# A change to a kernel

A Trainium2 kernel in Tile. Each change is traced through the code before it is run; then its result is given, and at the end why.

## The inputs

From the reference program:

~~~python
D_MODEL = 1024
BATCH = 1
SEQ = 256
DEPTH = 2
N_HEADS = 16
HEAD_DIM = 64
ATTN_DIM = N_HEADS * HEAD_DIM
ROT_DIM = HEAD_DIM // 4
ROPE_THETA = 500000.0
D_FF = 2816
FFN_RESIDUAL_WEIGHT = 0.5
N_A_LAYERS = DEPTH // 2
N_B_LAYERS = DEPTH - N_A_LAYERS
DILATION_PAIRS = ((128, 1), (512, 4), (2048, 16))
MOBA_BLOCK = 256
MOBA_TOPK = 3
MOBA_Q_CHUNK = 32
RMS_EPS = 1e-6
kernel_name = 'hybrid_dilated_moba_yoco'
_drawn_inputs = setup_inputs
def setup_inputs(seed: int = 0) -> dict:
    key = jax.random.key(seed)
    ks = jax.random.split(key, 18)
    f32 = jnp.float32
    def w(k, shape, fan_in):
        return jax.random.normal(k, shape, f32) * (fan_in ** -0.5)
    def gain(k, shape):
        return 1.0 + 0.02 * jax.random.normal(k, shape, f32)
    return {
        'x': jax.random.normal(ks[0], (BATCH, SEQ, D_MODEL), f32),
        'ffn1_norm': gain(ks[1], (DEPTH, D_MODEL)),
        'ffn1_w_gate': w(ks[2], (DEPTH, D_MODEL, D_FF), D_MODEL),
        'ffn1_w_up': w(ks[3], (DEPTH, D_MODEL, D_FF), D_MODEL),
        'ffn1_w_down': w(ks[4], (DEPTH, D_FF, D_MODEL), D_FF),
        'mix_norm': gain(ks[5], (DEPTH, D_MODEL)),
        'ffn2_norm': gain(ks[6], (DEPTH, D_MODEL)),
        'ffn2_w_gate': w(ks[7], (DEPTH, D_MODEL, D_FF), D_MODEL),
        'ffn2_w_up': w(ks[8], (DEPTH, D_MODEL, D_FF), D_MODEL),
        'ffn2_w_down': w(ks[9], (DEPTH, D_FF, D_MODEL), D_FF),
        'a_w_qkv': w(ks[10], (N_A_LAYERS, D_MODEL, 3 * ATTN_DIM), D_MODEL),
        'a_w_o': w(ks[11], (N_A_LAYERS, ATTN_DIM, D_MODEL), ATTN_DIM),
        'kv_norm': gain(ks[12], (D_MODEL,)),
        'kv_w': w(ks[13], (D_MODEL, 2 * ATTN_DIM), D_MODEL),
        'b_w_q': w(ks[14], (N_B_LAYERS, D_MODEL, ATTN_DIM), D_MODEL),
        'b_w_o': w(ks[15], (N_B_LAYERS, ATTN_DIM, D_MODEL), ATTN_DIM),
        'final_norm': gain(ks[16], (D_MODEL,)),
    }
def setup_inputs(seed=0):
    import zlib
    import numpy as np
    out = dict(_drawn_inputs(seed))
    spreads = {}
    factors = {'ffn1_norm': 4.464,
     'mix_norm': 6.527,
     'ffn2_norm': 5.076,
     'kv_norm': 8.0,
     'final_norm': 2.859}
    for name, (base, spread) in spreads.items():
        noise = np.random.default_rng([zlib.crc32(name.encode()), seed]).standard_normal(out[name].shape)
        drawn = base * np.exp(spread * noise) if base else spread * noise
        out[name] = __import__('jax').numpy.asarray(drawn.astype(out[name].dtype))
    for name, factor in factors.items():
        out[name] = (out[name] * factor).astype(out[name].dtype)
    return out
~~~

## The kernel

This version passes the check below. Lines that stand in the diff are not repeated here, as marked.

~~~python
from contextlib import ExitStack
import numpy as np
import concourse.bass as bass
import concourse.tile as tile
from concourse import mybir
from concourse.masks import make_identity
from concourse._compat import with_exitstack
F32 = mybir.dt.float32
F32R = mybir.dt.float32r
AF = mybir.ActivationFunctionType
ALU = mybir.AluOpType
P = 128
S = 256
NT = S // P
D = 1024
KD = D // P
F = 2816
KF = F // P
H = 16
DH = 64
HG = 4
NG = H // HG
ROT = 16
HALF = ROT // 2
LEAD = 4
EPS = 1e-6
SCALE = DH ** -0.5
BIG = 1e30
GAINS = [("ffn1_norm", 0), ("mix_norm", 0), ("ffn2_norm", 0), ("kv_norm", None),
         ("ffn1_norm", 1), ("mix_norm", 1), ("ffn2_norm", 1)]
def shape_constants():
    inv = np.float32(500000.0) ** (-np.arange(HALF, dtype=np.float32) / np.float32(HALF))
    ang = np.arange(S, dtype=np.float32)[:, None] * inv.astype(np.float32)[None, :]
    cos, sin = np.cos(ang).astype(np.float32), np.sin(ang).astype(np.float32)
    rot = np.zeros((NT, P, 2, ROT), np.float32)
    for t in range(NT):
        c, s = cos[t * P:(t + 1) * P], sin[t * P:(t + 1) * P]
        rot[t, :, 0] = np.concatenate([c, c], axis=1)
        rot[t, :, 1] = np.concatenate([-s, s], axis=1)
    diff = np.arange(S)[:, None] - np.arange(S)[None, :]
    causal = diff >= 0
    count = np.zeros((S, S), np.float32)
    for window, dil in ((128, 1), (512, 4), (2048, 16)):
        count += causal & (diff <= window) & (diff % dil == 0)
    masks = np.zeros((2, P, 3 * P), np.float32)
    for i, c in enumerate((count, causal.astype(np.float32))):
        with np.errstate(divide="ignore"):
            m = np.where(c > 0, np.log(np.maximum(c, 1)) / SCALE, -BIG).astype(np.float32)
        masks[i, :, :P] = m[:P, :P]
        masks[i, :, P:] = m[P:]
    return rot, masks
@with_exitstack
def trunk(ctx: ExitStack, tc: tile.TileContext, a: dict, out: bass.AP):
    nc = tc.nc
    PS = bass.MemoryType.PSUM
    const = ctx.enter_context(tc.tile_pool(name="const", bufs=1))
    rawp = ctx.enter_context(tc.tile_pool(name="rawp", bufs=4))
    wp = ctx.enter_context(tc.tile_pool(name="wp", bufs=8))
    xp = ctx.enter_context(tc.tile_pool(name="xp", bufs=1))
    ap_ = ctx.enter_context(tc.tile_pool(name="ap", bufs=22))
    ep = ctx.enter_context(tc.tile_pool(name="ep", bufs=5))
    pp = ctx.enter_context(tc.tile_pool(name="pp", bufs=2))
    sp = ctx.enter_context(tc.tile_pool(name="sp", bufs=4))
    accp = ctx.enter_context(tc.tile_pool(name="accp", bufs=5, space=PS))
    trp = ctx.enter_context(tc.tile_pool(name="trp", bufs=3, space=PS))
    def atile(shape, dt=F32, name="a"):
        return ap_.tile(shape, dt, tag="a", name=name)
    def acc(name):
        return accp.tile([P, 512], F32, tag="acc", name=name)
    def flat(ap):
        return ap.rearrange("p c n -> p (c n)")
    def parts_of(hi, lo, src, scale=1.0, later=None):
        def rest():
            if isinstance(scale, float):
                nc.vector.tensor_sub(lo, src, hi.bitcast(F32))
            else:
                nc.vector.scalar_tensor_tensor(lo, src, scale, hi.bitcast(F32), op0=ALU.mult, op1=ALU.subtract)
        nc.scalar.activation(hi, src, AF.Copy, scale=scale)
        (later or (lambda call: call()))(rest)
    def etile(name, dt=F32):
# ... lines 81 to 87 stand in the diff
    fill = const.tile([P, 512], BF16, name="fill")
    nc.vector.memset(fill, 1.0)
    busy = trt("busy")
    for i in range(11):
        nc.tensor.matmul(busy, fill[:, :P], fill, start=True, stop=True)
    mean = const.tile([P, 1], F32, name="mean")
    nc.vector.memset(mean, 1.0 / D)
    ones = const.tile([P, P], F32, name="ones")
    nc.vector.memset(ones, 1.0)
    expo = const.tile([P, 1], F32, name="expo")
    nc.vector.memset(expo, -0.5)
    def table(func, after):
        scrap = sp.tile([P, 1], F32, tag="scrap", name="scrap")
        nc.scalar.activation(scrap, after, func, scale=0.0)
    table(AF.Silu, expo)
    ident = const.tile([P, P], F32, name="ident")
# ... lines 104 to 114 stand in the diff
            nc.sync.dma_start(raw if dst is None else raw[:, :, dst], src)
        return pieces_of(name, raw, k, n)
    def pieces_of(name, raw, k, n):
        pieces = []
        for j in range(0, k, 1024 // n):
            kk = min(1024 // n, k - j)
            wh = wp.tile([P, kk, n], F32R, tag="wh", name=f"wh_{name}_{j}")
            wl = wp.tile([P, kk, n], F32R, tag="wl", name=f"wl_{name}_{j}")
            r = raw[:, j:j + kk, :]
            nc.scalar.activation(wh, r, AF.Copy)
            nc.vector.tensor_sub(wl, r, wh.bitcast(F32))
            for i in range(kk):
                pieces.append((wh[:, i, :], wl[:, i, :]))
        return pieces
    def opening(wg, wu, before):
        raws = [rawp.tile([P, KD, S], F32, tag="raw", name=f"raw_{n}0") for n in "gu"]
        for k in range(0, KD, 2):
            before(k)
            pieces = []
            part = slice(k % 4, k % 4 + 2)
            if k % 4 == 0:
                tiles = [[wp.tile([P, 4, S], F32R, tag=tag, name=f"{tag}_{n}0_{k}") for tag in ("wh", "wl")] for n in "gu"]
            for w, raw, (wh, wl) in zip((wg, wu), raws, tiles):
                nc.sync.dma_start(raw[:, k:k + 2, :], rows(w, k, 2, 0, S))
                nc.scalar.activation(wh[:, part], raw[:, k:k + 2, :], AF.Copy)
                nc.vector.tensor_sub(wl[:, part], raw[:, k:k + 2, :], wh[:, part].bitcast(F32))
                pieces.append((wh, wl))
            for i in range(part.start, part.stop):
                yield [(wh[:, i, :], wl[:, i, :]) for wh, wl in pieces]
    def rows(w, k0, k, c0, n):
        return w[k0 * P:(k0 + k) * P, c0:c0 + n].rearrange("(k p) n -> p k n", p=P)
    def product(accs, xh, xl, ws, first, last):
        for ac, (wh, wl) in zip(accs, ws):
            nc.tensor.matmul(ac, xh, wh, start=first, stop=False)
        for ac, (wh, wl) in zip(accs, ws):
            nc.tensor.matmul(ac, xh, wl, start=False, stop=False)
        for ac, (wh, wl) in zip(accs, ws):
            nc.tensor.matmul(ac, xl, wh, start=False, stop=last)
    def products_t(acs, wss, xs, first, last):
        for ac, ws in zip(acs, wss):
            for i, ((wh, wl), x) in enumerate(zip(ws, xs)):
                nc.tensor.matmul(ac, wh, flat(x), start=first and i == 0, stop=False)
# ... lines 157 to 194 stand in the diff
                diag = ep.tile([P, P], F32, tag="e", name=f"diag_{self.name}_{t}")
                nc.vector.tensor_scalar_mul(diag, ident, self.col[t])
# ... lines 197 to 204 stand in the diff
        def after(self, wait, call, *args):
            self.calls.append((self.now + wait, call, args))
            self.calls.sort(key=lambda c: c[0])
        def soon(self, call):
            self.after(0.7, call)
        def run_next(self):
            at, call, args = self.calls.pop(0)
            self.now = max(self.now, at)
            call(*args)
        def run(self, steps):
            for cost in steps:
                if cost is None:
                    self.run_next()
                    continue
                self.now += cost
                while self.calls and self.calls[0][0] <= self.now:
                    self.run_next()
    class Pieces:
        def __init__(self, specs):
            self.specs, self.raws, self.parts, self.rest = specs, [], [], []
        def load(self, u):
            while len(self.raws) <= min(u, len(self.specs) - 1):
                name, k, n, srcs = self.specs[len(self.raws)]
                raw = rawp.tile([P, k, n], F32, tag="raw", name=f"raw_{name}")
                for dst, src in srcs:
                    nc.sync.dma_start(raw if dst is None else raw[:, :, dst], src)
                self.raws.append(raw)
        def split(self, i):
            end = 2 * len(self.specs)
            while len(self.parts) <= min(i, end - 1):
                m = len(self.parts)
                u, j = divmod(m, 2)
                self.load(u + 2)
                name, k, n, _ = self.specs[u]
                k //= 2
                raw = self.raws[u][:, j * k:j * k + k]
                wh, wl = [wp.tile([P, k, n], F32R, tag=tag, name=f"{tag}_{name}_{j}") for tag in ("wh", "wl")]
                nc.scalar.activation(wh, raw, AF.Copy)
                self.parts.append([(wh[:, r, :], wl[:, r, :]) for r in range(k)])
                self.rest.append(lambda wl=wl, raw=raw, wh=wh: nc.vector.tensor_sub(wl, raw, wh.bitcast(F32)))
                while len(self.rest) > (m < end - 1):
                    self.rest.pop(0)()
# ... lines 247 to 265 stand in the diff
        nc.vector.tensor_add(s, ac[:, :S], s)
        return s
    def ffn_blocks(name, wg, wu, norm, first=None, beside=()):
        blocks = []
        def both(f, pair):
            acs = [acc(f"{name}_{n}{f}") for n in "gu"]
            cols = slice(f % 2 * P, (f % 2 + 1) * P)
            products_t(acs, [[(wh[:, cols], wl[:, cols]) for wh, wl in w] for w in pair], norm.x, True, True)
            return acs
        def close(f, gate, up):
            g = joined(gate, f"{name}_g{f}")
# ... lines 277 to 283 stand in the diff
            blocks.append(x)
        done = []
        def close_all():
            if done and norm.row is None:
                norm.spread()
            for args in done:
                close(*args)
            done.clear()
        for f in range(0, KF, 2):
            if f == 0 and first is not None:
                ws = opening(wg, wu, first)
            else:
                ws = zip(*[unit(f"{name}_{n}{f}", KD, S, [(None, rows(w, 0, KD, f * P, S))])
                           for n, w in (("g", wg), ("u", wu))])
# ... lines 298 to 310 stand in the diff
                continue
            pair = list(zip(*ws))
            for call in beside[f // 2 - 1:f // 2]:
                call()
            for i in (f, f + 1):
                acs = both(i, pair)
                close_all()
                done.append((i, *acs))
        close_all()
        return blocks
    def ffn(name, layer, which, norm, after, first=None, beside=()):
        wg, wu, wd = (a[f"ffn{which}_w_{n}"][layer] for n in ("gate", "up", "down"))
# ... lines 323 to 381 stand in the diff
        sn = rot[:, t, 1:2, :].to_broadcast([P, n, ROT])
        ta = sp.tile([P, n, ROT], F32, tag="rota", name=f"ra_{name}", bufs=2)
        tb = sp.tile([P, n, ROT], F32, tag="rotb", name=f"rb_{name}", bufs=2)
        nc.vector.tensor_mul(ta, v[:, :, :ROT], cs)
        nc.vector.tensor_mul(tb[:, :, :HALF], v[:, :, HALF:ROT], sn[:, :, :HALF])
        nc.vector.tensor_mul(tb[:, :, HALF:], v[:, :, :HALF], sn[:, :, HALF:])
        nc.vector.tensor_add(v[:, :, :ROT], ta, tb)
    def attention(agenda, operands, mask, name, blocks):
        segs = [slice(t * P, t * P + (t + 1) * P) for t in range(NT)]
        owns = [slice(i * DH, (i + 1) * DH) for i in range(2)]
        sms, pTs = {}, {}
        def scores(p):
            g, b = divmod(p, HG // 2)
            (hi, lo), _ = operands(g)
            ps = [trt(f"s_{name}{p}_{i}") for i in range(2)]
            for t, seg in enumerate(segs):
                for n, (q, k) in enumerate(((hi, hi), (hi, lo), (lo, hi))):
                    for i, own in enumerate(owns):
                        nc.tensor.matmul(ps[i][:, seg], q[own, b, t, :],
                                         k[own, 2 + b].rearrange("p t n -> p (t n)")[:, :(t + 1) * P],
                                         start=n == 0, stop=n == 2)
            nm = sp.tile([P, 2, NT], F32, tag="nm", name=f"nm_{name}{p}")
            ls = sp.tile([P, 2, NT], F32, tag="ls", name=f"ls_{name}{p}")
            for i in range(2):
                sm = sms[p, i] = atile([P, 3 * P], name=f"sm_{name}{p}_{i}")
                for t, seg in enumerate(segs):
                    nc.vector.tensor_tensor_reduce(sm[:, seg], ps[i][:, seg], mask[:, seg], scale=-SCALE, scalar=3e38,
                                                   op0=ALU.add, op1=ALU.min, accum_out=nm[:, i, t:t + 1])
                agenda.after(0.7 + 0.7 * i, soften, sm, nm[:, i], ls[:, i], p >= H // 2 - 2)
        def soften(sm, nm, ls, last):
            for t, seg in enumerate(segs):
                nc.scalar.activation(sm[:, seg], sm[:, seg], AF.Exp, bias=nm[:, t:t + 1], scale=-1.0,
                                     accum_out=ls[:, t:t + 1])
            agenda.after(1.3, scale, sm, ls, nc.vector if last else nc.gpsimd)
        def scale(sm, ls, engine):
            nc.vector.reciprocal(ls, ls)
            for t, seg in enumerate(segs):
                engine.tensor_scalar(sm[:, seg], sm[:, seg], ls[:, t:t + 1], None, op0=ALU.mult)
        def turn(p, i):
            tr = trt(f"pt_{name}{p}_{i}")[:, :3 * P]
            for n in range(3):
                nc.tensor.transpose(tr[:, n * P:(n + 1) * P], sms[p, i][:, n * P:(n + 1) * P], ident)
            pT = pTs[p, i] = pp.tile([P, 2, 3 * P], F32R, tag="pT", name=f"pT_{name}{p}_{i}")
            parts_of(pT[:, 0], pT[:, 1], tr, later=agenda.soon)
        def values(p):
            g, b = divmod(p, HG // 2)
            po = acc(f"po_{name}{p}")
            s = etile(f"o_{name}{p}")
            vs = operands(g)[1]
            acs = [po[:, i * S:(i + 1) * S] for i in range(2)]
            for i, ac in enumerate(acs):
                pT = pTs[p, i]
                v0, v1 = [flat(v[:, 2 * b + i]) for v in vs]
                for n in range(2):
                    nc.tensor.matmul(ac, v0, pT[:, n, :S], start=n == 0, stop=False)
                for n in range(2):
                    nc.tensor.matmul(ac[:, P:], v1, pT[:, n, S:], start=False, stop=n == 1)
            for own, ac in zip(owns, acs):
                nc.scalar.activation(s[own], ac[DH:], AF.Copy)
            agenda.soon(lambda: close(p, s, acs))
        def close(p, s, acs):
            for own, ac in zip(owns, acs):
                nc.vector.tensor_add(s[own], ac[:DH], s[own])
            x = atile([P, 2, S], F32R, name=f"oT_{name}{p}")
            agenda.soon(lambda: parts_of(x[:, 0], x[:, 1], s, later=agenda.soon))
            agenda.after(1.5, arrived, x)
        def arrived(x):
            blocks.append(x)
            if len(blocks) == KD:
                table(AF.Silu, x[:, 0, 0:1].bitcast(F32))
        return scores, turn, values
    def mixer(name, segs, plan, wo, mask, after):
        n = HG * DH
        blocks, heads, qks, vss = [], {}, {}, {}
        specs = []
        for i, (norm, x, parts) in enumerate(segs):
            ends = [0]
            for part in parts:
                ends.append(ends[-1] + part[3])
            for k0 in range(0, KD, 4):
                specs.append((f"{''.join(part[0] for part in parts)}{name}{i}_{k0}", 4, ends[-1],
                              [(slice(at, at + c), rows(w, k0, 4, c0, c)) for at, (_, w, c0, c, _) in zip(ends, parts)]))
        base = 2 * len(specs)
        specs += [(f"{name}o_{u}", 2, D, [(None, rows(wo, 2 * u, 2, 0, D))]) for u in range(KD // 2)]
        pieces = Pieces(specs)
        agenda = Agenda()
        scores, turn, values = attention(agenda, lambda g: (qks[g], vss.get(g)), mask, name, blocks)
        def turns(p):
            for i in range(2):
                turn(p, i)
        def turn_in(g, t):
            if t == 0:
                qks[g] = [ap_.tile([P, 4, NT, P], F32R, tag=f"qk{i}", name=f"qk{i}_{name}{g}", bufs=2) for i in "hl"]
            tr = trt(f"qt_{name}{g}_{t}")
            for i, kind in enumerate("qk"):
                s = heads[kind, g, t].rearrange("p a b -> p (a b)")
                for k in range(2):
                    at = (2 * i + k) * P
                    nc.tensor.transpose(tr[:, at:at + P], s[:, k * P:(k + 1) * P], ident)
            parts_of(*[x[:, :, t, :] for x in qks[g]], tr.rearrange("p (k n) -> p k n", n=P), later=agenda.soon)
            if t == NT - 1:
                for wait, step, p in plan[g]:
                    agenda.after(wait, {"s": scores, "t": turns, "v": values}[step], p)
        def evacuate(i, t, r, ac, parts):
            at, turned = 0, []
            wide = sum(c for kind, _, _, c, _ in parts if kind != "v")
            if wide:
                rt = atile([P, wide // DH, DH], name=f"rt_{name}{i}_{t}")
                nc.scalar.activation(flat(rt), ac[:, :wide], AF.Copy, scale=r)
                agenda.soon(lambda: rotate(rt, t, f"{name}{i}_{t}"))
            for kind, _, _, c, first in parts:
                for j in range(c // n):
                    src = ac[:, at:at + n]
                    if kind == "v":
                        v = atile([P, HG, 2, DH], F32R, name=f"vs_{name}{first + j}_{t}")
                        vss.setdefault(first + j, []).append(v)
                        parts_of(v[:, :, 0], v[:, :, 1], src.rearrange("p (j d) -> p j d", d=DH), r, later=agenda.soon)
                    else:
                        heads[kind, first + j, t] = rt[:, at // DH:at // DH + HG]
                        turned.append(first + j)
                    at += n
            for g in sorted(set(turned)):
                if ("q", g, t) in heads and ("k", g, t) in heads:
                    agenda.after(3.2, turn_in, g, t)
        def projections():
            for i, (norm, x, parts) in enumerate(segs):
# ... lines 508 to 513 stand in the diff
                            yield 0.68
                        if k0 + 4 == KD:
                            if norm.col is None:
# ... lines 517 to 535 stand in the diff
    def steps(g):
        return [(3.0, "s", 2 * g), (8.0, "s", 2 * g + 1), (11.0, "t", 2 * g), (13.8, "v", 2 * g),
                (16.5, "t", 2 * g + 1), (19.3, "v", 2 * g + 1)]
    def ending(at):
        return [(at + 2.8 * i + wait, step, 4 + i) for i in range(4) for wait, step in ((0.0, "t"), (2.4, "v"))]
    mixer("a", [qk[0], v[0], qk[1], qk[2], qk[3], v[1]],
# ... lines 542 to 550 stand in the diff
    k2, v2 = [(n3, xkv, [(kind, wkv, c0 + 2 * n, 2 * n, 2)]) for kind, c0 in (("k", 0), ("v", H * DH))]
# ... lines 552 to 578 stand in the diff
        for part in parts[t][2:]:
            nc.gpsimd.tensor_tensor(v, v, part, op=ALU.add)
        r = sp.tile([P, 1], F32, tag="rmsf", name=f"rms_{t}")
        nc.gpsimd.tensor_tensor(r, v, expo, op=ALU.pow)
        nc.scalar.activation(outs[t][0], outs[t][0], AF.Copy, scale=r)
# ... lines 584 to 592 stand in the diff
    import concourse.bacc as bacc
    from concourse.bass_utils import run_bass_kernel_spmd
    nc = bacc.Bacc("TRN2", target_bir_lowering=False, num_devices=1, dynamic_dma_scratch_size=1024)
    rot, masks = shape_constants()
    x = np.asarray(inputs["x"])[0]
    xT = x.T.reshape(KD, P, S).transpose(1, 0, 2)
# ... lines 599 to 605 stand in the diff
    out = nc.dram_tensor("out_0_dram", (1, S, D), F32, kind="ExternalOutput").ap()
    with tile.TileContext(nc) as tc:
        trunk(tc, args, out)
    r = run_bass_kernel_spmd(nc, [arrays], core_ids=[0])
    return r.results[0]["out_0_dram"]
~~~

## The check

Each version is built for the chip and then run in the instruction-level simulator with its race detector on. The run must end, and the outputs must be finite and agree with the reference within bounds. A version can fail by a data race, a semaphore race, a deadlock, NaN or inf, wrong values, a read of memory that it has not written, or a refusal by the build. The simulator fills memory that was never written with NaN and refuses most reads of bytes that still belong to an earlier tile. Tile gives a tile its slot at its first write; tiles of one tag take their slots in the order in which the code first writes them, while other ready work may be reordered; a deadlock over slots is found when the kernel is built.

## Change 1, to the kernel above

~~~diff
--- before.py
+++ after.py
@@ -81,7 +81,7 @@
         return ep.tile([P, S], dt, tag="e", name=name)
     def trt(name):
         return trp.tile([P, 512], F32, tag="tr", name=name)
-    hT = const.tile([P, KD, S], F32, name="hT")
+    h = const.tile([P, NT, D], F32, name="h")
     gT = const.tile([P, len(GAINS) * KD], F32, name="gT")
     nc.scalar.dma_start(gT, a["gains"])
     BF16 = mybir.dt.bfloat16
@@ -104,11 +104,11 @@
     make_identity(nc, ident)
     rot = const.tile([P, NT, 2, ROT], F32, name="rot")
     masks = const.tile([P, 2, 3 * P], F32, name="masks")
-    gfin = const.tile([P, D], F32, name="gfin")
     def late_constants():
         nc.sync.dma_start(rot, a["rot"].rearrange("t p c n -> p t c n"))
         nc.sync.dma_start(masks, a["masks"].rearrange("i p n -> p i n"))
-        nc.sync.dma_start(gfin, a["final_norm"].rearrange("(o d) -> o d", o=1).to_broadcast([P, D]))
+    def residual():
+        nc.sync.dma_start(h, a["x"].rearrange("(t p) d -> p t d", p=P))
     def unit(name, k, n, srcs):
         raw = rawp.tile([P, k, n], F32, tag="raw", name=f"raw_{name}")
         for dst, src in srcs:
@@ -157,38 +157,45 @@
         for ac, ws in zip(acs, wss):
             for i, ((wh, wl), x) in enumerate(zip(ws, xs)):
                 nc.tensor.matmul(ac[:, :S], wl, x[:, 0, :], start=False, stop=last and i == len(ws) - 1)
-    def gain(k, gi, name, tag="x"):
+    def gain(k, gi, name, src, tag="x"):
         x = xp.tile([P, 2, S], F32R, tag=f"{tag}{k}", name=f"x_{name}_{k}")
         g = gT[:, gi * KD + k:gi * KD + k + 1]
-        parts_of(x[:, 0, :], x[:, 1, :], hT[:, k, :], g)
+        parts_of(x[:, 0, :], x[:, 1, :], src, g)
         return x
-    def by_token(xs):
-        return [[tuple(x[:, i, t * P:(t + 1) * P] for i in range(2)) for x in xs] for t in range(NT)]
+    class Rows:
+        def __init__(self, xs):
+            self.xs = xs
+        def __getitem__(self, t):
+            return [tuple(x[:, i, t * P:(t + 1) * P] for i in range(2)) for x in self.xs]
     class Norm:
-        def __init__(self, gi, name):
-            self.gi, self.name, self.x, self.col, self.row = gi, name, [], None, None
-        def block(self, k):
-            self.scale(k)
-            self.square(k)
-        def scale(self, k):
-            self.x.append(gain(k, self.gi, self.name))
-        def square(self, k):
+        def __init__(self, gi, name, also=None):
+            self.gi, self.name, self.also = gi, name, also
+            self.x, self.x2, self.col, self.row, self.late = [], [], None, None, []
+        def scale(self, k, src):
+            self.x.append(gain(k, self.gi, self.name, src))
+        def square(self, k, src):
             if k == 0:
                 self.ss = sp.tile([P, S], F32, tag="ss", name=f"ss_{self.name}", bufs=1)
-                nc.scalar.activation(self.ss, hT[:, k, :], AF.Square)
+                nc.scalar.activation(self.ss, src, AF.Square)
             else:
                 sq = etile(f"sq_{self.name}_{k}")
-                nc.scalar.activation(sq, hT[:, k, :], AF.Square)
+                nc.scalar.activation(sq, src, AF.Square)
                 nc.gpsimd.tensor_tensor(self.ss, self.ss, sq, op=ALU.add)
         def finish(self):
-            ps = trt(f"col_{self.name}")
-            for t in range(NT):
-                nc.tensor.matmul(ps[:, t:t + 1], self.ss[:, t * P:(t + 1) * P], mean, start=True, stop=True)
             v = sp.tile([P, NT], F32, tag="var", name=f"v_{self.name}")
-            nc.vector.tensor_scalar_add(v, ps[:, :NT], EPS)
+            if self.late is None:
+                nc.vector.scalar_tensor_tensor(v, self.sums[:, :, 0], EPS, self.sums[:, :, 1], op0=ALU.add, op1=ALU.add)
+            else:
+                ps = trt(f"col_{self.name}")
+                for t in range(NT):
+                    nc.tensor.matmul(ps[:, t:t + 1], self.ss[:, t * P:(t + 1) * P], mean, start=True, stop=True)
+                nc.vector.tensor_scalar_add(v, ps[:, :NT], EPS)
             r = sp.tile([P, NT], F32, tag="rms", name=f"c_{self.name}")
             nc.gpsimd.tensor_tensor(r, v, expo.to_broadcast([P, NT]), op=ALU.pow)
+            half = sp.tile([P, NT], F32, tag="half", name=f"half_{self.name}")
+            nc.vector.tensor_scalar_mul(half, r, 0.5)
             self.col = [r[:, t:t + 1] for t in range(NT)]
+            self.half = [half[:, t:t + 1] for t in range(NT)]
         def spread(self):
             ps = trt(f"row_{self.name}")[:, :S]
             for t in range(NT):
@@ -197,8 +204,33 @@
                 nc.tensor.matmul(ps[:, t * P:(t + 1) * P], ones, diag, start=True, stop=True)
             self.row = sp.tile([P, S], F32, tag="row", name=f"r_{self.name}", bufs=1)
             nc.vector.tensor_copy(self.row, ps)
-        def xs(self):
-            return by_token(self.x)
+        def part(self, t, c):
+            if not c and not t:
+                self.sums = sp.tile([P, NT, 2], F32, tag="sums", name=f"sums_{self.name}")
+            junk = atile([P, 512], name=f"sq_{self.name}_{t}{c}")
+            nc.scalar.activation(junk, h[:, t, c * 512:(c + 1) * 512], AF.Square, scale=D ** -0.5,
+                                 accum_out=self.sums[:, t, c:c + 1])
+        def turn(self, c):
+            trs = []
+            for j in range(2):
+                tr = trt(f"x_{self.name}_{c}{j}")
+                for i in range(2):
+                    k = 4 * c + 2 * j + i
+                    for t in range(NT):
+                        nc.tensor.transpose(tr[:, (2 * i + t) * P:(2 * i + t + 1) * P], h[:, t, k * P:(k + 1) * P], ident)
+                    src = tr[:, i * S:(i + 1) * S]
+                    self.scale(k, src)
+                    if self.also is not None:
+                        self.x2.append(gain(k, self.also, f"{self.name}2", src, "kx"))
+        def last(self):
+            if self.late is not None:
+                self.turn(1)
+                self.late = None
+                self.finish()
+        def done(self, t, c):
+            self.part(t, c)
+            if (t, c) == (0, 1):
+                self.turn(0)
     class Agenda:
         def __init__(self):
             self.now, self.calls = 0.0, []
@@ -247,19 +279,30 @@
         def __getitem__(self, i):
             self.split(i + LEAD)
             return self.parts[i]
-    def down_t(name, w, blocks, norm):
-        for p in range(KD // 2):
-            acs = [acc(f"dn_{name}_{2 * p + b}") for b in range(2)]
-            for k0 in range(0, KF, KD):
-                k = min(KD, KF - k0)
-                ws = unit(f"{name}_{p}_{k0}", k, S, [(None, rows(w, k0, k, p * S, S))])
-                cut = [[tuple(v[:, b * P:(b + 1) * P] for v in pair) for pair in ws] for b in range(2)]
-                products_t(acs, cut, blocks[k0:k0 + k], k0 == 0, k0 + k == KF)
-            for b, ac in enumerate(acs):
-                d = 2 * p + b
-                for half in (ac[:, :S], ac[:, S:]):
-                    nc.vector.scalar_tensor_tensor(hT[:, d, :], half, 0.5, hT[:, d, :], op0=ALU.mult, op1=ALU.add)
-                norm.block(d)
+    TURNED = [(0, 0, 0, 512), (1, 0, 0, 512), (0, 1, 0, 512), (1, 1, 0, 512)]
+    def down(name, w, blocks, scale, segs, done, tail=4):
+        accs = [acc(f"dn_{name}_{t}_{c}_{o}")[:, :n] for t, c, o, n in segs]
+        held = []
+        def cols(i, ws):
+            _, c, o, n = segs[i]
+            return tuple(w[:, c * 512 + o:c * 512 + o + n] for w in ws)
+        def lhs(k, t):
+            return [blocks[k][:, i, t * P:(t + 1) * P] for i in range(2)]
+        for u in range(KF // 2):
+            for i, ws in enumerate(unit(f"{name}_{u}", 2, D, [(None, rows(w, 2 * u, 2, 0, D))])):
+                k = 2 * u + i
+                if k < KF - tail:
+                    for t in range(NT):
+                        mine = [i for i, seg in enumerate(segs) if seg[0] == t]
+                        product([accs[i] for i in mine], *lhs(k, t), [cols(i, ws) for i in mine], k == 0, False)
+                else:
+                    held.append((k, ws))
+        for i, (t, c, o, n) in enumerate(segs):
+            for k, ws in held:
+                product(accs[i:i + 1], *lhs(k, t), [cols(i, ws)], False, k == KF - 1)
+            hc = h[:, t, c * 512 + o:c * 512 + o + n]
+            nc.vector.scalar_tensor_tensor(hc, accs[i], scale[t], hc, op0=ALU.mult, op1=ALU.add)
+            done(*segs[i])
     def joined(ac, name):
         s = etile(f"j_{name}")
         nc.scalar.activation(s, ac[:, S:], AF.Copy)
@@ -277,7 +320,6 @@
             nc.vector.tensor_mul(g, g, norm.row)
             nc.scalar.activation(g, g, AF.Silu)
             u = joined(up, f"{name}_u{f}")
-            nc.gpsimd.tensor_tensor(u, u, norm.row, op=ALU.mult)
             nc.vector.tensor_mul(g, g, u)
             x = atile([P, 2, S], F32R, name=f"act_{name}_{f}")
             parts_of(x[:, 0], x[:, 1], g)
@@ -298,13 +340,14 @@
             if f == 0:
                 acs = [[(trt if i and n == "u" else acc)(f"{name}_{n}{i}") for n in "gu"] for i in range(2)]
                 for k, pair in enumerate(ws):
+                    if k == 1 and first is None:
+                        norm.last()
                     for i in range(2):
                         for ac, (wh, wl) in zip(acs[i], pair):
                             cols = slice(i * P, (i + 1) * P)
                             products_t([ac], [[(wh[:, cols], wl[:, cols])]], norm.x[k:k + 1], k == 0, k == KD - 1)
                 if first is not None:
-                    for k in range(KD - 2, KD):
-                        norm.square(k)
+                    first(KD)
                 if norm.col is None:
                     norm.finish()
                 done += [(i, *acs[i]) for i in range(2)]
@@ -323,59 +366,29 @@
         blocks = ffn_blocks(name, wg, wu, norm, first, beside)
         if which == 1:
             table(AF.Exp, blocks[-1][:, 0, 0:1].bitcast(F32))
-        down_t(name, wd, blocks, after)
-    def down_last(name, w, nk, blocks, h, weight, part, after, tail=4):
-        segs = [[(0, 0, 512), (1, 0, 512)], [(0, 0, 512), (1, 0, 256), (1, 256, 256)]]
-        accs = [[acc(f"dn_{name}_{t}_{c}_{o}")[:, :n] for c, o, n in segs[t]] for t in range(NT)]
-        held = []
-        def cols(t, ws):
-            return [tuple(w[:, c * 512 + o:c * 512 + o + n] for w in ws) for c, o, n in segs[t]]
-        for u in range(nk // 2):
-            for i, ws in enumerate(unit(f"{name}_{u}", 2, D, [(None, rows(w, 2 * u, 2, 0, D))])):
-                k = 2 * u + i
-                if k < nk - tail:
-                    for t in range(NT):
-                        product(accs[t], *blocks[t][k], cols(t, ws), k == 0, False)
-                else:
-                    held.append((k, ws))
-        for t in range(NT):
-            for i, (c, o, n) in enumerate(segs[t]):
-                for k, ws in held:
-                    product(accs[t][i:i + 1], *blocks[t][k], cols(t, ws)[i:i + 1], False, k == nk - 1)
-                hc = h[t][c][:, o:o + n]
-                nc.vector.scalar_tensor_tensor(hc, accs[t][i], weight, hc, op0=ALU.mult, op1=ALU.add)
-                part(t, slice(c * 512 + o, c * 512 + o + n))
-            after(t)
-    def out_t(name, pieces, base, blocks, norm, tail=3):
-        accs = [acc(f"ot_{name}_{i}") for i in range(KD // 2)]
+        down(f"{name}_d", wd, blocks, norm.half, TURNED, lambda t, c, o, n: after.done(t, c))
+    def out_x(name, pieces, base, blocks, norm, tail=3):
+        accs = [acc(f"ot_{name}_{t}{c}") for t, c, _, _ in TURNED]
         def step(i, k, ws):
-            wh, wl = ws
-            for j in range(2):
-                d = slice((2 * i + j) * P, (2 * i + j + 1) * P)
-                ac = accs[i][:, j * S:(j + 1) * S]
-                hi, lo = blocks[k][:, 0, :], blocks[k][:, 1, :]
-                nc.tensor.matmul(ac, wh[:, d], hi, start=k == 0 and j == 0, stop=False)
-                nc.tensor.matmul(ac, wh[:, d], lo, start=False, stop=False)
-                nc.tensor.matmul(ac, wl[:, d], hi, start=False, stop=k == KD - 1 and j == 1)
+            t, c, _, _ = TURNED[i]
+            product([accs[i]], *[blocks[k][:, j, t * P:(t + 1) * P] for j in range(2)],
+                    [tuple(w[:, c * 512:(c + 1) * 512] for w in ws)], k == 0, k == KD - 1)
         for k in range(KD - tail):
             ws = pieces[base + k][0]
             while len(blocks) <= k:
                 yield None
-            for i in range(KD // 2):
+            for i in range(4):
                 step(i, k, ws)
-                yield 0.72
+                yield 0.68
         held = [(k, pieces[base + k][0]) for k in range(KD - tail, KD)]
         while len(blocks) < KD:
             yield None
-        for i in range(KD // 2):
+        for i, (t, c, _, _) in enumerate(TURNED):
             for k, ws in held:
                 step(i, k, ws)
-            for j in range(2):
-                d = 2 * i + j
-                nc.vector.tensor_add(hT[:, d, :], accs[i][:, j * S:(j + 1) * S], hT[:, d, :])
-                norm.scale(d)
-        for d in range(KD):
-            norm.square(d)
+            hc = h[:, t, c * 512:(c + 1) * 512]
+            nc.vector.tensor_add(hc, accs[i], hc)
+            norm.done(t, c)
     def rotate(v, t, name):
         n = v.shape[1]
         cs = rot[:, t, 0:1, :].to_broadcast([P, n, ROT])
@@ -508,6 +521,9 @@
                 acs = [acc(f"{''.join(part[0] for part in parts)}_{name}{i}_{t}") for t in range(NT)]
                 for k0 in range(0, KD, 4):
                     for t in range(NT):
+                        if i == 0 and k0 == 0 and t == 1:
+                            for seg in segs:
+                                seg[0].last()
                         for k in range(k0, k0 + 4):
                             w = pieces[4 * i + k // 2][k % 2]
                             product([acs[t]], *x[t][k], [w], k == 0, k == KD - 1)
@@ -517,19 +533,22 @@
                                 norm.finish()
                             evacuate(i, t, norm.col[t], acs[t], parts)
         agenda.run(projections())
-        agenda.run(out_t(f"{name}o", pieces, base, blocks, after))
+        agenda.run(out_x(f"{name}o", pieces, base, blocks, after))
+    xT = {}
     def first(k):
-        nc.sync.dma_start(hT[:, k:k + 2, :], a["xT"][:, k:k + 2, :])
-        for i in range(k, k + 2):
-            n0.scale(i)
+        if k < KD:
+            xT[k] = xp.tile([P, 2, S], F32, tag=f"kx{k // 2}", name=f"xT_{k}")
+            nc.sync.dma_start(xT[k], a["xT"][:, k:k + 2, :])
+            for i in range(2):
+                n0.scale(k + i, xT[k][:, i, :])
         for i in range(k - 2, k):
             if i >= 0:
-                n0.square(i)
+                n0.square(i, xT[i - i % 2][:, i % 2, :])
     n0, n1, n2 = Norm(0, "n0"), Norm(1, "n1"), Norm(2, "n2")
-    n3, n5, n6 = Norm(4, "n3"), Norm(5, "n5"), Norm(6, "n6")
-    ffn("f10", 0, 1, n0, n1, first)
+    n3, n5, n6 = Norm(4, "n3", 3), Norm(5, "n5"), Norm(6, "n6")
+    ffn("f10", 0, 1, n0, n1, first, beside=[residual])
     late_constants()
-    xs = n1.xs()
+    xs = Rows(n1.x)
     w, n = a["a_w_qkv"][0], HG * DH
     qk = [(n1, xs, [("q", w, g * n, n, g), ("k", w, H * DH + g * n, n, g)]) for g in range(NG)]
     v = [(n1, xs, [("v", w, 2 * H * DH + g * n, 2 * n, g)]) for g in (0, 2)]
@@ -542,9 +561,8 @@
           [steps(0), steps(1), [(2.5, "s", 4), (7.0, "s", 5)], [(2.2, "s", 6), (5.7, "s", 7)] + ending(7.4)],
           a["a_w_o"][0], masks[:, 0, :], n2)
     ffn("f20", 0, 2, n2, n3)
-    kx = []
-    ffn("f11", 1, 1, n3, n5, beside=[lambda k=k: kx.append(gain(k, 3, "kx", "kx")) for k in range(KD)])
-    xkv, xq = by_token(kx), n5.xs()
+    ffn("f11", 1, 1, n3, n5)
+    xkv, xq = Rows(n3.x2), Rows(n5.x)
     wq, wkv = a["b_w_q"][0], a["kv_w"]
     kv = [(n3, xkv, [("k", wkv, g * n, n, g), ("v", wkv, H * DH + g * n, n, g)]) for g in range(2)]
     q = [(n5, xq, [("q", wq, g * n, 2 * n, g)]) for g in (0, 2)]
@@ -552,27 +570,23 @@
     mixer("b", [kv[0], q[0], kv[1], k2, q[1], v2],
           [steps(0), steps(1), [], [(2.0 + 2.3 * i, "s", 4 + i) for i in range(4)] + ending(7.4)],
           a["b_w_o"][0], masks[:, 1, :], n6)
+    gfin = [xp.tile([P, 512], F32, tag=f"kx{c}", name=f"gfin_{c}") for c in range(2)]
+    for c in range(2):
+        nc.sync.dma_start(gfin[c], a["final_norm"].rearrange("(o d) -> o d", o=1)[:, c * 512:(c + 1) * 512].to_broadcast([P, 512]))
     blocks = ffn_blocks("f21", a["ffn2_w_gate"][1], a["ffn2_w_up"][1], n6)
-    h = [[xp.tile([P, 512], F32, tag=f"kx{2 * t + c}", name=f"h_{t}_{c}") for c in range(2)] for t in range(NT)]
-    for t in range(NT):
-        for c in range(2):
-            tr = trt(f"h_{t}_{c}")
-            for k in range(4):
-                nc.tensor.transpose(tr[:, k * P:(k + 1) * P], hT[:, 4 * c + k, t * P:(t + 1) * P], ident)
-            nc.scalar.activation(h[t][c], tr, AF.Copy)
     parts = [[], []]
     outs = [[None, None] for t in range(NT)]
-    def finish_part(t, cols):
-        n = cols.stop - cols.start
-        part = sp.tile([P, 1], F32, tag="ssqf", name=f"ssq_{t}_{cols.start}", bufs=5)
-        junk = atile([P, 512], name=f"sq_{t}_{cols.start}")[:, :n]
-        c, o = divmod(cols.start, 512)
-        src = h[t][c][:, o:o + n]
+    def finish_part(t, c, o, n):
+        part = sp.tile([P, 1], F32, tag="ssqf", name=f"ssq_{t}_{c}_{o}", bufs=5)
+        junk = atile([P, 512], name=f"sq_{t}_{c}_{o}")[:, :n]
+        src = h[:, t, c * 512 + o:c * 512 + o + n]
         nc.scalar.activation(junk, src, AF.Square, scale=D ** -0.5, accum_out=part)
         parts[t].append(part)
         if o == 0:
             outs[t][c] = atile([P, 512], name=f"out_{t}_{c}")
-        nc.vector.tensor_mul(outs[t][c][:, o:o + n], src, gfin[:, cols])
+        nc.vector.tensor_mul(outs[t][c][:, o:o + n], src, gfin[c][:, o:o + n])
+        if c * 512 + o + n == D:
+            finish(t)
     def finish(t):
         v = sp.tile([P, 1], F32, tag="varf", name=f"var_{t}")
         nc.gpsimd.tensor_scalar(v, parts[t][0], parts[t][1], EPS, op0=ALU.add, op1=ALU.add)
@@ -584,9 +598,8 @@
         nc.vector.tensor_scalar_mul(outs[t][1], outs[t][1], r)
         for c in range(2):
             (nc.scalar, nc.sync)[c].dma_start(out[0, t * P:(t + 1) * P, c * 512:(c + 1) * 512], outs[t][c])
-    down_last("f21_d", a["ffn2_w_down"][1], KF,
-              [[tuple(x[:, i, t * P:(t + 1) * P] for i in range(2)) for x in blocks] for t in range(NT)],
-              h, 0.5, finish_part, finish)
+    down("f21_d", a["ffn2_w_down"][1], blocks, n6.half,
+         [(0, 0, 0, 512), (0, 1, 0, 512), (1, 0, 0, 512), (1, 1, 0, 256), (1, 1, 256, 256)], finish_part)
 _INS = ["ffn1_w_gate", "ffn1_w_up", "ffn1_w_down", "ffn2_w_gate", "ffn2_w_up", "ffn2_w_down",
         "a_w_qkv", "a_w_o", "kv_w", "b_w_q", "b_w_o", "final_norm"]
 def kernel(**inputs):
@@ -599,7 +612,7 @@
     rows = [np.asarray(inputs[n] if layer is None else inputs[n][layer]) for n, layer in GAINS]
     gains = np.concatenate([g.reshape(KD, P) for g in rows]).T
     arrays, args = {}, {}
-    for name, v in [(n, inputs[n]) for n in _INS] + [("xT", xT), ("gains", gains), ("rot", rot), ("masks", masks)]:
+    for name, v in [(n, inputs[n]) for n in _INS] + [("x", x), ("xT", xT), ("gains", gains), ("rot", rot), ("masks", masks)]:
         v = np.ascontiguousarray(v)
         arrays[f"in_{name}_dram"] = v
         args[name] = nc.dram_tensor(f"in_{name}_dram", v.shape, mybir.dt.from_np(v.dtype), kind="ExternalInput").ap()
~~~

### Trace

1. The diff, hunk by hunk.
- `hT` [P,8,256] becomes `h` [P,2,1024] in `const`: 8 KiB per partition either way.
- `gfin` (4 KiB) leaves `const`; `residual()` loads `h` from the new input `x`.
- `gain`, `scale` and `square` take a `src`; `Rows` replaces `by_token`; `Norm` gains `late`, `half`, `sums`, `part`, `turn`, `last`, `done`.
- `down_t` becomes `down`: four or five `acc` banks, token rows.
- `close` drops the multiply of `u` by `norm.row`; opening blocks call `norm.last()` or `first(KD)`.
- `down_last` goes; `out_t` becomes `out_x`, yielding 0.68 instead of 0.72 per step.
- The mixer calls `last()` at i=0, k0=0, t=1.
- `first` loads `xT` into tags kx0..kx3; `n3` carries `also=3`; `gfin` uses tags kx0 and kx1; the last FFN uses `down`.

2. Space and names. `const` loses 4 KiB. `sp` gains `half` and `sums`, four slots each of 8 and 16 payload bytes. The kx tiles stay 2 KiB each. `x` is added to `arrays` and `args`, so `a["x"]` resolves. `residual` is `beside[0]`, called at f=2 through `beside[0:1]`, before `down` reads `h`. This closes.

3. Is the FFN algebra intact? `g` still takes `norm.row` before Silu. The factor on `u` is per token, so it commutes with the down product and returns as `half = 0.5*r` in `scalar_tensor_tensor(hc, accs[i], scale[t], hc, ...)`. Token t sits on the partitions, and `norm.half` is read after `finish` set it. Closed.

4. Is `turn` ahead of its data? `TURNED` runs (0,0), (1,0), (0,1), (1,1). At (0,1), `turn(0)` transposes columns 0..511 of both token tiles, and both are updated. `last()` runs `turn(1)` after `down` has returned. In the FFN that is at k=1, when `norm.x` already has entries 0..3; in the mixer it precedes t=1, with t=0 using only k 0..3. `late = None` then sends `finish` to `sums`, both columns of which were written for both t. Closed.

5. PSUM slots. In an FFN opening one `tr` slot holds `u1`, and `turn(1)` takes the other two of three. `down` holds four of five `acc` slots, which its evacuations free in order. `out_x` also holds four, leaving one for `po`. No cycle of waits appears.

6. Does the altered yield cost matter? `Agenda` decides emission order from these costs. The block tiles come from `close`:
`agenda.soon(lambda: parts_of(x[:, 0], x[:, 1], s, later=agenda.soon))` and `agenda.after(1.5, arrived, x)`.
With `close` run at T, the hi copy is due at T+0.70. The lo subtraction is due 0.70 after the moment the hi copy actually ran, and `arrived` is due at T+1.50.
With ticks of 0.72: hi at T+0.72, lo due T+1.42, before `arrived`.
With ticks of 0.68: T+0.68 is too early, hi runs at T+1.36, and lo is due T+2.06, after `arrived`. So the order flips whenever both calls run on 0.68 ticks. Does a reader fall into that gap?

7. Set the clock for mixer "a". Segment 4 is `qk[3]`; its t=1 `evacuate` runs at E, and `turn_in(3, 1)` is due E+3.2. Ticks are 0.68, so it runs at tick 5, E+3.40. Call that 0.
Segment 5 gives 8 × 2 = 16 ticks after E, so `projections()` ends at tick 11 on this clock, 7.48.
`ending(7.4)` gives `values(4..7)` at 9.8, 12.6, 15.4 and 18.2.

8. First trips of `out_x`: k=0..3 need blocks 0..3, from p=0..3. `v` for p=3 is due at 19.3 − 21.76 = −2.46; its block arrives at tick 2 and its lo at tick 3, well before 7.48. Four steps per k put k=4 at tick 27 (18.36).

9. Middle trip, block 4: `values(4)` at tick 15 (10.20), `close` at tick 17 (11.56), hi at tick 19 (12.92), `arrived` at tick 20, lo at tick 21 (due 13.62). Use begins at tick 27, so the inversion is harmless. Block 5 has `arrived` at tick 24, lo at tick 25. Block 6 has `close` at tick 25 (17.00), hi at tick 27, `arrived` at tick 28, lo at tick 29; it is used only in the held phase, after tick 31.

10. Last trip, block 7: `values(7)`, due 18.2, runs at tick 27 (18.36). `close` is due 19.06; tick 28 is 19.04, so it runs at tick 29 (19.72). Hi is due 20.42; tick 30 is 20.40, so hi runs at tick 31 (21.08). Lo is then queued at 21.78, while `arrived` is queued at 21.22.
The loop `for k in range(KD - tail)` has 5 × 4 = 20 yields, 11 + 20 = 31, so it ends exactly at tick 31 with seven blocks. `while len(blocks) < KD: yield None` pops the earliest call, which is `arrived` at 21.22. `blocks` becomes eight and the loop stops.

11. Does anything still run the lo call? The held phase calls `step(i, k, ws)` and `norm.done` with no further yield. The generator ends, `run` returns, and `agenda` is local to `mixer`. The `nc.vector.tensor_sub` into `x[:, 1]` of `oT_a7` is never emitted. Yet `step(i, 7, ws)` calls `product`, whose `nc.tensor.matmul(ac, xl, wh, ...)` reads `blocks[7][:, 1, ...]`. Tile cannot order a write that does not exist, so this occurs on every schedule.

12. Cross-check with the former 0.72 from the same 7.48: `values(7)` at 18.28, `close` at 19.00, hi at 19.72, lo due 20.42 run at 20.44, `arrived` due 20.50. The lo call preceded the read, which agrees with the passing version.

13. What do the bytes hold? `x` is an `atile`, one of 22 rotating slots of tag "a", and only `x[:, 0]` was written. The lo half still carries an earlier tile's bytes or unwritten memory, and the simulator refuses such a read.

14. Remaining places: `finish(t)` fires on c*512+o+n == 1024 after all parts of that t, and its third GpSimd add covers the split of t=1. `gfin` waits for the `x2` readers in kx0 and kx1. These close.

15. Weighing: the one fault found is certain and lies in mixer "a", ahead of all later stages. The forecast is a read of `oT_a7`'s low half that was never written; wrong values would follow only if that read were tolerated.

Verdict before the run: it reads memory that it has not written, or goes out of bounds (chance of passing: 4 in 100).

### Result

The version read memory that it had not written, or went out of bounds.

~~~text
RuntimeError: Attempt to read data for sbuf tensor oT_a7_3061 (id: 473) accessed memory that's potentially conflicting with
  - vs_a1_0_2097 (line 67, id: 335)
~~~

## Trying a fix

Steps 6 to 11 already found this fault. The refused read of `oT_a7_3061` (id 473) is the missing low half of block 7; its bytes still belong to `vs_a1_0_2097` (line 67, id 335). `oT_b7` risks it too, so one call should subtract and append.

~~~diff
--- before.py
+++ after.py
@@ -457,7 +457,7 @@
                 nc.vector.tensor_add(s[own], ac[:DH], s[own])
             x = atile([P, 2, S], F32R, name=f"oT_{name}{p}")
-            agenda.soon(lambda: parts_of(x[:, 0], x[:, 1], s, later=agenda.soon))
-            agenda.after(1.5, arrived, x)
-        def arrived(x):
+            agenda.soon(lambda: parts_of(x[:, 0], x[:, 1], s, later=lambda rest: agenda.after(0.7, arrived, x, rest)))
+        def arrived(x, rest):
+            rest()
             blocks.append(x)
             if len(blocks) == KD:
~~~

A block now enters `blocks` only after its low half is emitted, in both mixers and for any yield cost. Block 4 is appended at tick 21, ahead of its use at tick 27; block 7 is popped in the held wait, so no call is left behind. No tile or slot is added. The remaining risk is a later fault hidden by this stop; the `last`, `sums`, `half` and `gfin` paths check out when recounted. Chance of passing: 90 in 100.

The patched version passed the check.

The run confirms that the low halves now precede their reads, and no later fault appeared; the patched version was not run on a chip. It cures the fault: one queued call subtracts and appends. It gives up the fixed 1.5 wait, so block 4 is counted at tick 21 instead of 20. What is still queued when a mixer's second `agenda.run` ends is still never emitted; the tick counts leave nothing there.

## Why change 1 failed

The rule that decides comes from the kernel's own code: `run_next` emits only what is popped, and `run` returns when its steps end, whatever is still queued. The call that writes a tile must therefore be popped before the code that reads the tile is traced. If the call that publishes the tile is what lets the reader go on, it must not overtake the write, unless something else still pops the write before the read. The same `close` lines stood in the passing kernel, where the ticks of `yield 0.72` kept the two in order for block 7; blocks closed on the 0.68 ticks of `projections()`, such as block 3, were already published before their low halves, harmlessly, because those were emitted before their use. A chip would be harmed: the matmul would multiply stale bytes (not run).

The trace in hindsight. The forecast was right, and steps 6, 10 and 11, which decided it, hold when recounted.

Step 5 is false in "`down` holds four of five `acc` slots": the last call, `f21_d`, passes five segments and holds all five. `close_all()` ends the users before it, so no fault follows, and the patched version passed with it.

Step 13 left open "an earlier tile's bytes or unwritten memory"; the message settles it as an earlier tile's bytes. The trace named no second fault, and the run of the patched version showed none.

To carry over. When a change alters a step cost that drives a queue of deferred emissions, recompute the order of each deferred write against the call that publishes its tile and against the tile's first reader, and check that no needed call stays queued when the last generator run on that queue ends.
